# A change to a kernel

A Trainium2 kernel in raw Bass. Each change is traced through the code before it is run; then its result is given, and at the end why.

## The inputs

From the reference program:

~~~python
D_MODEL = 1024
BATCH = 1
SEQ = 256
DEPTH = 1
PLE_DIM = 256
EPS = 1e-6
RET_HEADS = 4
RET_DK = 128
RET_DV = 128
RET_CHUNK = 128
SWA_HEADS = 8
SWA_KV_HEADS = 2
SWA_GROUP = SWA_HEADS // SWA_KV_HEADS
SWA_HD = 64
WINDOW = 128
N_GROUPS = 4
EXPERTS_PER_GROUP = 8
N_EXPERTS = N_GROUPS * EXPERTS_PER_GROUP
EXPERT_FF = 256
TOP_K = 2
RET_QK = RET_HEADS * RET_DK
RET_V = RET_HEADS * RET_DV
SWA_Q = SWA_HEADS * SWA_HD
SWA_KV = SWA_KV_HEADS * SWA_HD
IN_SPLITS = (RET_QK, RET_QK, RET_V, RET_V, SWA_Q, SWA_KV, SWA_KV, D_MODEL, D_MODEL)
IN_WIDTH = sum(IN_SPLITS)
DEPTH_2 = 2
CTX_LEN = 256
GRID_W = 64
N_BRANCHES = 3
NA_HEADS = 8
NA_HEAD_DIM = 64
NA_WIDTH = NA_HEADS * NA_HEAD_DIM
NA_WIN_H = 8
NA_WIN_W = 16
GM_GROUPS = 4
GM_CHUNK = 128
GM_GROUP_DIM = 128
GM_WIDTH = GM_GROUPS * GM_GROUP_DIM
MLA_HEADS = 8
MLA_Q_RANK = 256
MLA_KV_RANK = 128
MLA_NOPE = 64
MLA_ROPE = 32
MLA_V = 64
MLA_QK = MLA_NOPE + MLA_ROPE
ROPE_AXIS_PAIRS = MLA_ROPE // 4
ROPE_THETA = 10000.0
def setup_inputs(seed=0):
    out = dict(first_inputs(seed))
    for name, value in second_inputs(seed + 1).items():
        if name != "x":
            out[name + "_2"] = value
    return out
def setup_inputs(seed=0):
    import zlib
    import numpy as np
    out = dict(_drawn_inputs(seed))
    spreads = {}
    factors = {'ret_gn_g': 3.67,
     'q_norm_g': 4.237,
     'k_norm_g': 4.325,
     'b_router_group': 3.081,
     'b_router_expert': 2.678,
     'ple_gate_norm_g': 8.0,
     'ple_norm_g': 6.32,
     'ctx_2': 3.168,
     'g_norm1_2': 8.0,
     'g_norm2_2': 5.313,
     'na_q_gain_2': 8.0,
     'na_k_gain_2': 8.0,
     'na_rpb_2': 43.308,
     'gm_ln_g_2': 8.0,
     'gm_ln_b_2': 8.0,
     'gm_b_s_2': 8.0,
     'mla_cq_gain_2': 8.0,
     'mla_ckv_gain_2': 8.0,
     'mla_w_uq_2': 2.936,
     'mla_q_gain_2': 8.0,
     'mla_k_gain_2': 8.0,
     'attn_sinks': 8.0}
    for name, (base, spread) in spreads.items():
        noise = np.random.default_rng([zlib.crc32(name.encode()), seed]).standard_normal(out[name].shape)
        drawn = base * np.exp(spread * noise) if base else spread * noise
        out[name] = jnp.asarray(drawn.astype(out[name].dtype))
    for name, factor in factors.items():
        out[name] = (out[name] * factor).astype(out[name].dtype)
    return out
~~~

## The kernel

This version passes the check below. Parts that the changes do not touch are left out, as marked.

~~~python
from contextlib import ExitStack
import numpy as np
import concourse.bass as bass
from concourse import mybir
F32 = mybir.dt.float32
F32R = mybir.dt.float32r
ALU = mybir.AluOpType
ACT = mybir.ActivationFunctionType
AX = mybir.AxisListType
P = 128
D = 1024
KD = D // P
S = 256
ST = S // P
EPS = 1e-6
NEG = -1e30
RET_H, RET_D = 4, 128
SWA_H, SWA_D, SWA_KV = 8, 64, 2
N_GROUPS, PER_GROUP, FF = 4, 8, 256
# ... lines 20 to 24 left out
MLA_H, MLA_QK, MLA_NOPE, MLA_ROPE, MLA_V = 8, 96, 64, 32, 64
FFN = 4 * D
HEADS = [h + kind * MLA_H for h in range(MLA_H) for kind in range(2)]
C1 = dict(rq=0, rk=512, rv=1024, rg=1536, sq=2048, sk=2560, sv=2688, gates=2816)
# ... lines 29 to 40 left out
N_VEC = _n
LC_G, LC_B, LC_WS, LC_BS, N_LC = 0, 512, 1024, 1536, 2048
RING = 3
SLOT = 2048
CHUNK = 1024
BUFS = 3
FIRST = 2
# ... lines 48 to 50 left out
ACC = 4
# ... lines 52 to 56 left out
LANES = P // LANE
ROUNDS = 12
TWO = (3, 5, 7, 9, 11)
# ... lines 60 to 64 left out
def experts_of(r):
    if r == 0:
        return list(range(LANES))
    first = LANES + 3 * (r - 1) - sum(x < r for x in TWO)
# ... lines 69 to 73 left out
class Plan:
    def __init__(self):
        self.blocks = []
        self.block_at = {}
        self.block_end = {}
        self.tiles = []
        self.tile_at = {}
        self.freed = {}
        self.read = {"act": 0, "dve": 0}
        self.chunks = []
        self.chunk_end = []
        self.chunk_tile = []
        self.parts = 0
        self.floor = 0
        self.floors = []
        self.banks = tuple(range(ACC))
        self.turn = 0
        self.bank_at = {}
        self.before = []
        self.last_on = {}
    def rotate(self, banks):
        self.banks = banks
        self.turn = len(self.tiles)
    def block(self, name, source, kt, cols):
        self.block_at[name] = len(self.blocks)
# ... lines 99 to 105 stand in the diff
        self.tile_at[name] = at
        self.tiles.append((name, reader))
        self.read[reader] += 1
        self.freed[name] = (reader, self.read[reader])
        if block is not None:
            self.block_end[block] = ("tile", len(self.tiles))
# ... lines 112 to 117 left out
    def fm(self, names, source, reader, behind=None):
        for i in range(0, len(names), 2):
            n = min(2, len(names) - i)
            name = "w_" + names[i]
            self.block(name, source[:, i * P:(i + n) * P], KD, n * P)
            for j in range(n):
                self.tile(names[i + j], reader)
                self.chunk(name, 0, KD, j * P, P, ("tile", len(self.tiles)), len(self.tiles))
                for extra in (behind or {}).get(i + j, []):
                    self.tile(*extra)
    def fm_half(self, names, source, reader):
        name = "w_" + names[0]
        self.block(name, source, KD // 2, 4 * P)
        for c in range(2):
            for j in range(2):
                self.tile(names[2 * c + j], reader)
            self.chunk(name, 0, KD // 2, c * 2 * P, 2 * P, ("tile", len(self.tiles)), len(self.tiles))
# ... lines 135 to 142 left out
        for hf in range(2):
# ... lines 144 to 149 left out
            end = ("part", self.parts) if q < 3 else ("tile", len(self.tiles))
# ... lines 151 to 153 left out
    def finish(self):
        need, last, land = [], 0, []
        for b, (name, *_) in enumerate(self.blocks):
            if b >= RING:
                kind, count = self.block_end[self.blocks[b - RING][0]]
                if kind == "tile":
                    last = max(last, count)
            land.append(last)
        last = 0
        for i, (b, *_) in enumerate(self.chunks):
            last = max(last, land[b], self.floors[i])
            if i >= BUFS:
                last = max(last, self.chunk_tile[i - BUFS])
            need.append(last)
# ... lines 168 to 179 stand in the diff
    first, n = {"q": (0, 4), "cq": (4, 2), "u": (6, 4 if l == 0 else 2)}[name]
    return {j: [(f"B{l}norm{first + j}", "act")] for j in range(n)}
def make_plan(t):
    plan = Plan()
    plan.tile("n_mix", "act")
    w = t["w_in"]
    at = lambda name, n=512: w[:, C1[name]:C1[name] + n]
    plan.fm(four("sq"), at("sq"), "act")
    plan.fm(["sk0", "sk1"], t["w_sk"], "act")
    plan.tm("sv", at("sv", P), ST, P, "act")
    plan.fm(four("rq"), at("rq"), "act", {j: [(f"hn1_{j}", "act")] for j in range(3)})
    plan.fm(four("rk")[0:2], at("rk")[:, 0:2 * P], "act")
# ... lines 192 to 209 stand in the diff
    plan.tile("router", "act")
    plan.chunk("w_router", 0, KD, 0, 36, ("tile", len(plan.tiles)), len(plan.tiles))
    plan.tile("logits", "dve")
    plan.n_before_moe = len(plan.blocks)
# ... lines 214 to 217 left out
        L = f"B{l}"
        tok = 2 * S if l == 0 else S
        w = t["w_in_2"][l]
        at = lambda name, n=512: w[:, C2[name]:C2[name] + n]
# ... lines 222 to 259 left out
def program(nc, t, out):
    plan = make_plan(t)
    ctx = ExitStack()
    with ctx:
# ... lines 264 to 270 left out
        def sem(name):
            return ctx.enter_context(nc.semaphore(name))
        X = sb("X", [P, KD, 2 * S])
# ... lines 274 to 276 left out
        A, AR = views("A", [P, 16384], "AR", [P, 16384])
        BR = sb("BR", [P, 4096])
        SQ = sb("SQ", [P, 2, 512])
        SCR, CR = views("SCR", [P, BUFS * 2 * CHUNK], "CR", [P, BUFS, 2, CHUNK])
        R = sb("R", [P, 2, 512])
        TMP = sb("TMP", [P, 2, 512])
        CST = sb("CST", [P, 3, P])
        VEC = sb("VEC", [P, N_VEC])
        LC = sb("LC", [P, N_LC])
        ROPE = sb("ROPE", [P, 2 * S + 2 * P])
        MOD = sb("MOD", [P, 2, 48, 2])
# ... lines 288 to 294 left out
        EPS_COL = VEC[:, 0:1]
# ... lines 296 to 302 left out
        NS = cut(4096, KD, 512)
        NS2 = cut(0, KD, 512)
        RQ, RK, RV, RG = cut(0, 4, S), cut(1024, 4, S), cut(2048, ST, 512), cut(3072, 4, S)
        QK, SV, YR, YS = cut(4096, 6, S), cut(5632, ST, P), cut(5888, 4, S), cut(6912, 4, S)
        RSM = cut(7936, 2, 384)
        BRET = BR[:, 0:1536].rearrange("p (h n) -> p h n", h=RET_H)
        BSWA = BR[:, 1536:3584].rearrange("p (h n) -> p h n", h=SWA_H)
        XS = cut(0, 2, KD * P).rearrange("p g (d n) -> p g d n", d=KD)
        YHI, YLO = AR[:, 2048:3072], AR[:, 3072:4096]
# ... lines 312 to 334 left out
        RX, at = {}, 0
# ... lines 336 to 354 left out
        loaded_in = sem("loaded_in")
        landed = [sem(f"weights_landed{i}") for i in range(RING)]
        loaded_x = sem("loaded_x")
        part_used, hi_done, lo_done = sem("part_used"), sem("chunk_high_done"), sem("chunk_split")
        norm_hi = sem("norm_high_done")
        summed = sem("squares_summed")
        tile_ready = sem("tile_ready")
        freed = {"act": sem("tile_freed_by_act"), "dve": sem("tile_freed_by_dve")}
        phase = {e: sem(f"phase_{e}") for e in ("pe", "act", "dve")}
# ... lines 364 to 370 stand in the diff
        scores_ready, negmax, exp_done, probs = (sem("scores_ready"), sem("negmax_ready"), sem("exp_done"),
                                                 sem("probs_ready"))
        pt_ready, pt_copied, o_ready, o_stored = (sem("pt_ready"), sem("pt_copied"), sem("o_ready"),
                                                  sem("o_stored"))
        branch_hi, branch_split = sem("branch_high"), sem("branch_split")
        merged, merged_hi, merged_split = sem("merged"), sem("merged_high"), sem("merged_split")
# ... lines 377 to 411 left out
        def lens(l):
            T = 2 * S if l == 0 else S
            return dict(
# ... lines 415 to 419 left out
                Y=BR[:, 0:KD * T].rearrange("p (k n) -> p k n", k=KD))
        KRB, KRF, KRG, KRM = PS[:, 4, :], PS[:, 5, :], A[:, 10240:10752], A[:, 10752:11264]
        def part(at, n, T):
# ... lines 423 to 428 left out
        def merged_parts(k, T):
            lo = 4096 if T == S else (8192 if k < 4 else 12288 - 4 * T)
            hi = 8192 if T == S else 4096
            return AR[:, hi + k * T:hi + k * T + T], AR[:, lo + k * T:lo + k * T + T]
# ... lines 433 to 447 left out
        def lane_weights(n, at):
            W, O = pair_lanes(n // 2), over_pair(n // 2)[:, n % 2 * CHUNK + at:n % 2 * CHUNK + at + 512]
# ... lines 450 to 474 left out
        def bank_of(name):
            return PS[:, plan.bank_at[name], :]
# ... lines 477 to 490 left out
        BANDS = ["rk2", "rk3", "rv", "rg0", "rg1", "rg2", "rg3"]
# ... lines 492 to 607 left out
        def _(gp):
# ... lines 609 to 641 left out
            for st in range(2):
                gp.dma_start(SCM[st], t["c_rows"][:, st * D:st * D + D]).then_inc(c_between, 16)
            gp.wait_ge(tile_ready, plan.tile_at["B0mix3"] + 1)
            for n in range(MOD_EARLY, MOD_TILES):
                load_mod(0, n)
            gp.wait_ge(tile_ready, plan.tile_at["B0out7"] + 1)
            gp.dma_start(BR[:, 2 * D:4 * D], t["c_rows"]).then_inc(c_again, 16)
# ... lines 649 to 653 left out
            gp.dma_start(BR[:, :], t["na_bias"][1]).then_inc(bias1_loaded, 16)
        @block.tensor
# ... lines 656 to 662 stand in the diff
                pe.drain().then_inc(phase["pe"], 1)
                for e in ("act", "dve"):
                    pe.wait_ge(phase[e], ph[0])
            def end_phase():
                ph[0] += 1
                pe.drain().then_inc(phase["pe"], 1)
            def open_tile(name):
                before = plan.before[plan.tile_at[name]]
                if before is not None:
                    reader, count = plan.freed[plan.tiles[before][0]]
                    pe.wait_ge(freed[reader], count)
                return bank_of(name)
            def weights(name):
                n = plan.block_at[name]
                _, _, kt, cols = plan.blocks[n]
                pe.wait_ge(landed[n % RING], 16 * (n // RING + 1))
                return ring[:, n % RING, 0:kt * cols].rearrange("p (k n) -> p k n", k=kt)
            def fm(W, tile, c0, M, rhs, kt, T):
                bank = open_tile(tile)
                for k in range(kt):
                    mm = pe.matmul(bank[0:M, 0:T], W[:, k, c0:c0 + M], rhs(k), start=(k == 0), stop=(k == kt - 1))
                mm.then_inc(tile_ready, 1)
            def split_weights():
                i = c["chunk"]
                c["chunk"] += 1
                pe.wait_ge(lo_done, i + 1)
                return chunk_views(i)[1:]
            def product(bank, w, x, k, start, stop, skip=False):
                (wh, wl), (xh, xl) = w, x
                pe.matmul(bank, wh, xh, start=start, stop=False, skip_group_check=skip)
                pe.matmul(bank, wh, xl, start=False, stop=False, skip_group_check=skip)
                return pe.matmul(bank, wl, xh, start=False, stop=stop, skip_group_check=skip)
            def fm3(tile, T, x=None):
# ... lines 696 to 703 stand in the diff
            def fm3_first(tiles, T):
                banks = [open_tile(tile) for tile in tiles]
                W = [split_weights() for _ in tiles]
                for k in range(KD):
                    pe.wait_ge(normed, waits.pop(0))
                    for bank, w in zip(banks, W):
                        mm = product(bank[:, 0:T], [part[:, k, :] for part in w], (HH[:, k, 0:T], HL[:, k, 0:T]),
                                     k, k == 0, k == KD - 1)
                        if k == KD - 1:
                            mm.then_inc(tile_ready, 1)
            opened = []
            def context_half(tile):
                bank, W = open_tile(tile), split_weights()
# ... lines 717 to 721 left out
            def other_half(tiles):
                for k in range(KD):
                    pe.wait_ge(normed, waits.pop(0))
# ... lines 725 to 729 left out
            def tm3(name, n, cols):
                banks = [open_tile(f"{name}{j}") for j in range(n)]
                for q in range(4):
                    W = split_weights()
# ... lines 734 to 743 left out
            def tm3_small(name, n, cols, bias=None):
                W = split_weights()
# ... lines 746 to 783 left out
            def attention_steps(units, L):
# ... lines 785 to 788 left out
                def scores(p):
# ... lines 790 to 797 left out
                    for u in us:
                        bank, bias = score_bank(u0 + u, L), units[u]["bias"]
# ... lines 800 to 802 left out
                def turn(p):
# ... lines 804 to 816 left out
                def values(p):
                    bank = value_bank(p0 + p, L)
                    pe.wait_ge(pt_copied, u0 + 2 * p + 2)
                    if L == "A" and p:
                        pe.wait_ge(o_stored, p0 + p)
                    elif p0 + p >= 2:
                        pe.wait_ge(o_stored, p0 + p - 1)
# ... lines 824 to 831 left out
            def attention(units, L):
                scores, turn, values = attention_steps(units, L)
# ... lines 834 to 836 left out
                for p in range(n_pairs):
                    turn(p)
                    if p + 2 < n_pairs:
                        scores(p + 2)
# ... lines 841 to 851 stand in the diff
                            if j % 2 == 0:
                                W = split_weights()
                            at = slice((j % 2) * P, (j % 2) * P + P)
                            for k in range(4):
                                if hf == 0 and j == 0:
                                    c["branch"] += 1
                                    pe.wait_ge(branch_split, c["branch"])
# ... lines 859 to 870 stand in the diff
            h_ready(1)
            fm3_first([f"sq{j}" for j in range(FIRST)], S)
            for j in range(FIRST, 4):
                fm3(f"sq{j}", S)
            for j in range(SWA_KV):
                fm3(f"sk{j}", S)
            tm3_small("sv", ST, P)
            for j in range(4):
                fm3(f"rq{j}", S)
                if j < 3:
                    head_sums([f"hn1_{j}"])
            for j in range(2):
                fm3(f"rk{j}", S)
            band_scores, band_turn, band_values = attention_steps(swa_units(), "A")
# ... lines 885 to 890 stand in the diff
                if name == "rv":
                    tm3("rv", ST, 512)
                else:
# ... lines 894 to 932 stand in the diff
            def embed(v):
# ... lines 934 to 954 left out
            W = split_weights()
# ... lines 956 to 1182 left out
        def _(act):
            ph = [0]
            c = dict(step=0, squares=0, rstd=0, hn=0, hnr=0, ml=0, unit=0, gate=0, x=0, chunk=0, scaled=0, merged=0)
            def next_phase():
                ph[0] += 1
                act.drain().then_inc(phase["act"], 1)
                for e in ("pe", "dve"):
                    act.wait_ge(phase[e], ph[0])
# ... lines 1191 to 1194 left out
            def split(name, most=10 ** 6):
                while c["chunk"] < min(plan.split_by[plan.tile_at[name]], most):
                    i = c["chunk"]
                    c["chunk"] += 1
                    b = plan.chunks[i][0]
                    act.wait_ge(landed[b % RING], 16 * (b // RING + 1))
                    if i >= BUFS:
                        kind, count = plan.chunk_end[i - BUFS]
                        act.wait_ge(tile_ready if kind == "tile" else part_used, count)
                    src, hi, _ = chunk_views(i)
                    act.activation(hi, src, ACT.Copy).then_inc(hi_done, 1)
            def bank(name):
# ... lines 1207 to 1214 stand in the diff
            def ln_exp():
                act.preload_act_table_set("natural_log_exp_and_others")
            def norm_square(k, src, sq, x_tiles=None):
                if x_tiles:
                    split(x_tiles(k))
# ... lines 1220 to 1230 stand in the diff
                        behind[k]()
                    for st in range(T // S):
                        at = slice(st * S, st * S + S)
                        c["scaled"] += 1
                        act.wait_ge(scaled, c["scaled"])
                        if shift is None:
                            act.activation(HH[:, k, at], where[:, k, at], ACT.Copy).then_inc(norm_hi, 1)
                        else:
                            act.activation(HH[:, k, at], where[:, k, at], ACT.Identity, bias=shift(st, k)
                                           ).then_inc(norm_hi, 1)
            def evacuate(name, dst, func=ACT.Copy, M=P, T=512):
                act.activation(dst, bank(name)[0:M, 0:T], func).then_inc(freed["act"], 1)
# ... lines 1243 to 1284 left out
            def merge(L, ys, Y, T):
                n = len(ys)
                def merged_high(k):
                    c["merged"] += 1
                    act.wait_ge(merged, c["merged"])
                    act.activation(merged_parts(k, T)[0], Y[:, k, 0:T], ACT.Copy).then_inc(merged_hi, 1)
                for b in range(n):
                    for hf in range(2):
                        if L == "B0" and b == 0 and hf:
# ... lines 1294 to 1299 stand in the diff
                                if L == "A" and b == 0:
                                    act.wait_ge(ret_done, j + 1)
                                act.activation(branch_parts(b, T)[0][:, j, :], ys[b][:, j, 0:T], ACT.Copy
                                               ).then_inc(branch_hi, 1)
                            if b or hf:
# ... lines 1305 to 1315 stand in the diff
            for j in range(4):
                evacuate(f"sq{j}", QK[:, j, :], T=S)
                if 1 <= j <= ST:
                    if j == 1:
                        act.wait_ge(loaded_c, 16)
                    act.activation(SC[:, j - 1, :], SC[:, j - 1, :], ACT.Silu).then_inc(silu_c, 1)
# ... lines 1322 to 1326 left out
            act.wait_ge(freed["act"], plan.freed[f"sk{SWA_KV - 1}"][1])
            qk = QK.rearrange("p j n -> p (j n)")
            for j in range(4):
                if j < 3:
                    act.activation(SQ[:, j % 2, :], qk[:, j * 512:j * 512 + 512], ACT.Square).then_inc(hn_sq, 1)
                evacuate(f"rq{j}", RQ[:, j, :], T=S)
                if j < 3:
                    if j == 2:
                        act.wait_ge(hn_done, 1)
                    inverse_root(f"hn1_{j}", R[:, 1 - j % 2, :], 1.0 / 64, 512).then_inc(hn_rstd, 1)
            c["hn"] = 3
# ... lines 1338 to 1343 stand in the diff
                if name == "rv":
                    for j in range(ST):
                        evacuate(f"rv{j}", RV[:, j, :])
                else:
                    evacuate(name, (RK if name[1] == "k" else RG)[:, int(name[2]), :], T=S)
                for u in (2 * p + 2, 2 * p + 3):
                    band_expo(u)
                if p:
# ... lines 1352 to 1377 stand in the diff
            norm_high(S, where=NS2, behind={2: lambda: copy_ple(0), 4: lambda: copy_ple(1)})
            act.activation(LT, bank("router")[0:36, 0:S], ACT.Identity, bias=SM[0:36, 256:257]).then_inc(freed["act"], 1)
            act.wait_ge(freed["act"], plan.freed["router"][1])
            act.nop().then_inc(logits_copied, 1)
# ... lines 1382 to 1388 left out
            act.activation(RX["gexp"], RX["gsub"], ACT.Exp).then_inc(router_exp, 1)
# ... lines 1390 to 1392 left out
            act.activation(RX["ratio"], RX["dist"], ACT.Exp).then_inc(router_exp, 1)
# ... lines 1394 to 1473 left out
            for l in range(2):
# ... lines 1475 to 1522 left out
                def square(n):
                    i = HEADS[n]
                    Ti = T if i < MLA_H else 512
                    M = MLA_QK if i < MLA_H else MLA_NOPE
# ... lines 1527 to 1529 left out
                    act.activation(SQ[0:M, n % 2, 0:Ti], bank(f"{L}raw{i}")[0:M, 0:Ti], ACT.Square).then_inc(ml_sq, 1)
                square(0)
                for n, i in enumerate(HEADS):
# ... lines 1533 to 1537 left out
                    inverse_root(f"{L}ss{i}", R[:, n % 2, 0:Ti], 1.0 / MLA_QK, Ti).then_inc(ml_rstd, 1)
# ... lines 1539 to 1541 left out
                next_phase()
                attention(mla_units(l), L, True)
                next_phase()
                merge(L, [b["YN"], b["U"], b["YM"]], b["Y"], T)
# ... lines 1546 to 1553 stand in the diff
                def up(g):
                    for j in range(GT):
# ... lines 1556 to 1562 left out
                        act.wait_ge(freed["act"], plan.freed[name][1])
# ... lines 1564 to 1575 left out
        def _(dve):
# ... lines 1577 to 1579 left out
            def next_phase():
                ph[0] += 1
                dve.drain().then_inc(phase["dve"], 1)
                for e in ("pe", "act"):
                    dve.wait_ge(phase[e], ph[0])
# ... lines 1585 to 1588 left out
            def split(name, most=10 ** 6):
                while c["chunk"] < min(plan.split_by[plan.tile_at[name]], most):
                    c["chunk"] += 1
                    dve.wait_ge(hi_done, c["chunk"])
                    src, hi, lo = chunk_views(c["chunk"] - 1)
                    dve.tensor_tensor(lo, src, hi, ALU.subtract).then_inc(lo_done, 1)
            def bank(name):
                split(name)
                dve.wait_ge(tile_ready, plan.tile_at[name] + 1)
                return bank_of(name)
# ... lines 1599 to 1611 left out
            def norm(n, src, dst, T, gain, r=0):
                wait_rstd()
                for k in range(n):
                    dve.scalar_tensor_tensor(out=dst(k), in0=src(k), scalar=gain(k), in1=R[:, r, 0:T],
                                             op0=ALU.mult, op1=ALU.mult).then_inc(normed, 1)
                c["normed"] += n
# ... lines 1618 to 1641 left out
            def norm_modulated(T, n, l, shift_tile, where=NS):
                norm_split(T, lambda st, k: MA[:, n, st, k:k + 1],
                           lambda st, k: MOD[:, l, shift_tile + k, st:st + 1], where)
# ... lines 1645 to 1683 left out
            def merge(L, ys, Y, T):
                n = len(ys)
                def merged_rest(k):
                    c["merged_hi"] += 1
                    dve.wait_ge(merged_hi, c["merged_hi"])
                    hi, lo = merged_parts(k, T)
                    dve.tensor_tensor(lo, Y[:, k, 0:T], hi, ALU.subtract).then_inc(merged_split, 1)
                for b in range(n):
                    for j in range(4):
# ... lines 1693 to 1697 left out
                                          ).then_inc(branch_split, 1)
                        if L == "B0" and b:
# ... lines 1700 to 1714 stand in the diff
                            dve.tensor_tensor(dst, SG[:, j, 0:T], ps, ALU.mult).then_inc(freed["dve"], 1)
                            own(name)
                            if b:
                                ins = dve.tensor_tensor(y, y, TMP[:, j % 2, 0:T], ALU.add)
                                if b == n - 1:
# ... lines 1720 to 1733 stand in the diff
                    return x.rearrange("p (t o) -> p t o", o=1).broadcast_to([P, ST, n])
                def priority(n):
                    return VEC[:, at + 8 - n:at + 8].rearrange("p (o e) -> p o e", o=1).broadcast_to([P, ST, n])
# ... lines 1737 to 1739 left out
                dve.tensor_copy(RX["logits"], bank("logits")[:, 0:36 * ST]).then_inc(freed["dve"], 1)
# ... lines 1741 to 1756 left out
                first, second = tiles("first", PER_GROUP), tiles("second", PER_GROUP)
# ... lines 1758 to 1838 left out
            def modulate_next(l):
                if c["mod"][l] == len(steps[l]):
                    return
                n, st = steps[l][c["mod"][l]]
# ... lines 1843 to 1860 left out
            def modulation_bias(l, n0, n1):
                b0 = VEC_AT["bmod"][0] + MOD_TILES * l
                for st in range(2):
                    last = n1 if l == 0 or st == 0 else min(n1, 2 * KD)
# ... lines 1865 to 1873 left out
            for j, name in enumerate(four("sq") + ["sk0", "sk1", "sv0", "sv1"]):
                split(name)
                if 2 <= j:
                    modulate_next(0)
            qk = QK.rearrange("p j n -> p (j n)")
            for i in range(3):
                split(f"hn1_{i}")
                dve.wait_ge(hn_rstd, i + 1)
                x = qk[:, i * 512:i * 512 + 512]
# ... lines 1883 to 1917 stand in the diff
                at = slice(j * 512, j * 512 + 512)
                dve.scalar_tensor_tensor(out=yr[:, at], in0=bank(name), scalar=-1.0 / RET_D, in1=yr[:, at],
# ... lines 1920 to 1929 stand in the diff
                                              op0=ALU.mult, op1=ALU.mult))
                dve.scalar_tensor_tensor(out=YR[:, hd, :], in0=YR[:, hd, :], scalar=vec("ret_b", hd),
                                         in1=RG[:, hd, :], op0=ALU.add, op1=ALU.mult).then_inc(ret_done, 1)
            YA = BR[:, 0:KD * S].rearrange("p (k n) -> p k n", k=KD)
            merge("A", [YR, YS], YA, S)
            for j in range(KD):
# ... lines 1936 to 1939 left out
                dve.tensor_tensor(X[:, j, 0:S], X[:, j, 0:S], bank(name)[:, 0:S], ALU.add).then_inc(freed["dve"], 1)
                own(name)
                c["x"] += 1
                dve.nop().then_inc(x_ready, 1)
# ... lines 1944 to 2038 left out
            for l in range(2):
# ... lines 2040 to 2119 left out
                def scale(n):
# ... lines 2121 to 2159 left out
                for j in range(KD):
                    split(f"{L}out{j}")
# ... lines 2162 to 2169 stand in the diff
                        dve.wait_ge(hid_sq, hid0 + g * GT + j + 1)
                        dve.wait_ge(hid_hi, hid0 + g * GT + j + 1)
                        hi, lo = hidden(g, j, T)
                        dve.tensor_tensor(lo, SQ[:, j % 2, 0:T], hi, ALU.subtract).then_inc(hid_ready, 1)
                    for j in range(GT):
                        name = f"{L}up{g * GT + j}"
                        split(name)
                        dve.wait_ge(freed["act"], plan.freed[name][1])
# ... lines 2178 to 2180 left out
                        dve.tensor_tensor(SQ[:, j % 2, 0:T], relu, relu, ALU.mult).then_inc(hid_sq, 1)
# ... lines 2182 to 2292 left out
        w_in=i["w_in"][0],
# ... lines 2294 to 2315 left out
~~~

## The check

Each version is built for the chip and then run in the instruction-level simulator with its race detector on. The run must end, and the outputs must be finite and agree with the reference within bounds. A version can fail by a data race, a semaphore race, a deadlock, NaN or inf, wrong values, a read of memory that it has not written, or a refusal by the build. The simulator fills memory that was never written with NaN and refuses most reads of bytes that still belong to an earlier tile.

## Change 1, to the kernel above

~~~diff
--- before.py
+++ after.py
@@ -99,7 +99,7 @@
         self.blocks.append((name, source, kt, cols))
     def tile(self, name, reader, block=None):
         at = len(self.tiles)
-        bank = self.banks[(at - self.turn) % len(self.banks)] if len(self.banks) < ACC else at % ACC
+        bank = self.banks[(at - self.turn) % len(self.banks)]
         self.bank_at[name] = bank
         self.before.append(self.last_on.get(bank))
         self.last_on[bank] = at
@@ -168,12 +168,20 @@
         self.split_by = [sum(n <= t for n in need) for t in range(len(self.tiles))]
 def four(name, j0=0):
     return [f"{name}{j0 + j}" for j in range(4)]
-def merge_blocks(plan, L, w_in, gates, w_o, T):
+def merge_blocks(plan, L, w_in, gates, w_o, T, behind=None):
     for b, w in enumerate(w_o):
         for hf in range(2):
             c = gates + b * D + hf * 512
-            plan.fm(four(f"{L}gate{b}{hf}"), w_in[:, c:c + 512], "act")
-            plan.fm_half(four(f"{L}o{b}{hf}"), w[:, hf * 512:hf * 512 + 512], "dve")
+            last = b == len(w_o) - 1 and hf == 1
+            if last:
+                plan.rotate(tuple(range(2 * ACC)))
+                plan.fm_half(four(f"{L}o{b}{hf}"), w[:, hf * 512:hf * 512 + 512], "dve")
+            plan.fm(four(f"{L}gate{b}{hf}"), w_in[:, c:c + 512], "act", behind if b == hf == 0 else None)
+            if b == hf == 0:
+                plan.rotate(tuple(range(ACC)))
+            if not last:
+                plan.fm_half(four(f"{L}o{b}{hf}"), w[:, hf * 512:hf * 512 + 512], "dve")
+    plan.rotate(tuple(range(ACC)))
 def out_blocks(plan, L, w):
     plan.fm([f"{L}out{j}" for j in range(KD)], w, "dve")
 def norms_behind(l, name):
@@ -192,18 +200,10 @@
     plan.rotate((0, 1))
     plan.fm(four("rk")[2:4], at("rk")[:, 2 * P:4 * P], "act")
     plan.tm("rv", at("rv"), ST, 512, "act")
-    plan.fm(four("rg"), at("rg"), "act")
-    plan.rotate(tuple(range(ACC)))
-    plan.tile("ret_s0", "dve")
-    for h in range(RET_H):
-        if h + 1 < RET_H:
-            plan.tile(f"ret_s{h + 1}", "dve")
-        plan.tile(f"ret_y{h}", "act")
-    for j in range(2):
-        plan.tile(f"ret_mean{j}", "dve")
-    for j in range(2):
-        plan.tile(f"ret_var{j}", "act")
-    merge_blocks(plan, "A", w, C1["gates"], [t["w_ret_o"], t["w_swa_o"]], S)
+    plan.fm(four("rg"), at("rg"), "act", {j: [(f"ret_s{j}", "dve"), (f"ret_y{j}", "act")] for j in range(RET_H)})
+    plan.rotate(tuple(range(2 * ACC)))
+    merge_blocks(plan, "A", w, C1["gates"], [t["w_ret_o"], t["w_swa_o"]], S,
+                 {0: [("ret_mean0", "dve"), ("ret_mean1", "dve")], 1: [("ret_var0", "act"), ("ret_var1", "act")]})
     out_blocks(plan, "A", t["w_out"])
     plan.tile("n_ffn", "act")
     plan.block("w_router", t["w_r"], KD, 36)
@@ -364,7 +364,7 @@
         act_step, dve_step = sem("act_step"), sem("dve_step")
         squares, rstd, scaled, normed = sem("squares"), sem("rstd"), sem("scaled"), sem("normed")
         silu_c, evac = sem("silu_c"), sem("evacuated")
-        masked = sem("ret_masked")
+        masked, gated = sem("ret_masked"), sem("ret_gate_ready")
         ret_done = sem("retention_done")
         centred, varsq = sem("ret_centred"), sem("ret_varsq")
         hn_sq, hn_rstd = sem("head_squares"), sem("head_rstd")
@@ -656,7 +656,6 @@
         def _(pe):
             ph = [0]
             c = dict(squares=0, summed=0, normed=0, evac=0, hn=0, ml=0, unit=0, merged=0, chunk=0, branch=0)
-            out_waits = []
             waits = []
             def next_phase():
                 ph[0] += 1
@@ -696,8 +695,6 @@
                 bank = open_tile(tile)
                 W = split_weights()
                 for k in range(KD):
-                    if out_waits:
-                        pe.wait_ge(merged_split, out_waits.pop(0))
                     rhs = x(k) if x else (HH[:, k, 0:T], HL[:, k, 0:T])
                     mm = product(bank[:, 0:T], [w[:, k, :] for w in W], rhs, k, k == 0, k == KD - 1)
                 mm.then_inc(tile_ready, 1)
@@ -841,11 +838,12 @@
                     if p:
                         values(p - 1)
                 values(n_pairs - 1)
-            def merge(L, n, T):
+            def merge(L, n, T, first=0):
                 for b in range(n):
                     yh, yl = branch_parts(b, T)
                     for hf in range(2):
-                        for j in range(4):
+                        last = b == n - 1 and hf == 1
+                        for j in range(4 if last else first if b == hf == 0 else 0, 4):
                             fm3(f"{L}gate{b}{hf}{j}", T)
                         for j in range(4):
                             bank = open_tile(f"{L}o{b}{hf}{j}")
@@ -859,12 +857,20 @@
                                 mm = product(bank[:, 0:T], [w[:, k, at] for w in W], (yh[:, k, :], yl[:, k, :]), k,
                                              k == 0, k == 3)
                             mm.then_inc(tile_ready, 1)
+                        for j in range(4 if last else 0):
+                            fm3(f"{L}gate{b}{hf}{j}", T)
             def project_out(L, T):
-                for j in range(KD):
-                    if j == 0:
-                        for k in range(KD):
-                            c["merged"] += 1
-                            out_waits.append(c["merged"])
+                banks = [open_tile(f"{L}out{j}") for j in range(FIRST)]
+                W = [split_weights() for _ in range(FIRST)]
+                for k in range(KD):
+                    c["merged"] += 1
+                    pe.wait_ge(merged_split, c["merged"])
+                    for bank, w in zip(banks, W):
+                        mm = product(bank[:, 0:T], [part[:, k, :] for part in w], merged_parts(k, T), k, k == 0,
+                                     k == KD - 1)
+                        if k == KD - 1:
+                            mm.then_inc(tile_ready, 1)
+                for j in range(FIRST, KD):
                     fm3(f"{L}out{j}", T, lambda k: merged_parts(k, T))
             pe.wait_ge(loaded_x, 48)
             norm_sums("n_mix", KD, ns(S), S)
@@ -885,6 +891,19 @@
             pe.wait_ge(loaded_in, 16 * 3)
             pe.wait_ge(freed["act"], plan.freed["rq3"][1])
             pe.wait_ge(hn_done, 3)
+            def ret_scores(hd):
+                if hd == 0:
+                    pe.wait_ge(freed["act"], plan.freed["rv1"][1])
+                bank = open_tile(f"ret_s{hd}")
+                pe.matmul(bank[:, 0:S], RK[:, hd, 0:P], RQ[:, hd, :], start=True, stop=True)
+                pe.matmul(bank[:, S:S + P], RK[:, hd, P:S], RQ[:, hd, P:S], start=True, stop=True
+                          ).then_inc(tile_ready, 1)
+            def ret_values(hd):
+                bank = open_tile(f"ret_y{hd}")
+                pe.wait_ge(masked, hd + 1)
+                pe.matmul(bank[:, 0:S], RV[:, 0, hd * P:hd * P + P], RSM[:, hd % 2, 0:S], start=True, stop=False)
+                pe.matmul(bank[:, P:S], RV[:, 1, hd * P:hd * P + P], RSM[:, hd % 2, S:S + P], start=False, stop=True
+                          ).then_inc(tile_ready, 1)
             band_scores(0)
             band_scores(1)
             for p, name in enumerate(BANDS):
@@ -894,39 +913,31 @@
                     fm3(name, S)
                 if p:
                     band_values(p - 1)
+                if name[1] == "g":
+                    ret_scores(p - 3)
                 band_turn(p)
                 if p + 2 < SWA_H:
                     band_scores(p + 2)
-            pe.wait_ge(freed["act"], plan.freed["rv1"][1])
-            def ret_scores(hd):
-                bank = open_tile(f"ret_s{hd}")
-                pe.matmul(bank[:, 0:S], RK[:, hd, 0:P], RQ[:, hd, :], start=True, stop=True)
-                pe.matmul(bank[:, S:S + P], RK[:, hd, P:S], RQ[:, hd, P:S], start=True, stop=True
-                          ).then_inc(tile_ready, 1)
-            ret_scores(0)
-            for hd in range(RET_H):
-                if hd + 1 < RET_H:
-                    ret_scores(hd + 1)
-                if hd == 0:
-                    band_values(SWA_H - 2)
-                    band_turn(SWA_H - 1)
-                bank = open_tile(f"ret_y{hd}")
-                pe.wait_ge(masked, hd + 1)
-                pe.matmul(bank[:, 0:S], RV[:, 0, hd * P:hd * P + P], RSM[:, hd % 2, 0:S], start=True, stop=False)
-                pe.matmul(bank[:, P:S], RV[:, 1, hd * P:hd * P + P], RSM[:, hd % 2, S:S + P], start=False, stop=True
-                          ).then_inc(tile_ready, 1)
-            band_values(SWA_H - 1)
-            pe.wait_ge(evac, 1)
+                if name[1] == "g":
+                    ret_values(p - 3)
             yr = YR.rearrange("p h n -> p (h n)")
+            fm3("Agate000", S)
+            band_values(SWA_H - 2)
+            band_turn(SWA_H - 1)
+            pe.wait_ge(freed["act"], plan.freed[f"ret_y{RET_H - 1}"][1])
             for j in range(2):
                 pe.matmul(open_tile(f"ret_mean{j}"), ONES, yr[:, j * 512:j * 512 + 512], start=True, stop=True
                           ).then_inc(tile_ready, 1)
+            fm3("Agate001", S)
+            band_values(SWA_H - 1)
             for j in range(2):
                 bank = open_tile(f"ret_var{j}")
                 pe.wait_ge(varsq, j + 1)
                 pe.matmul(bank, ONES, SQ[:, j, :], start=True, stop=True).then_inc(tile_ready, 1)
-            end_phase()
-            merge("A", 2, S)
+            fm3("Agate002", S)
+            pe.wait_ge(o_stored, SWA_H)
+            fm3("Agate003", S)
+            merge("A", 2, S, 4)
             project_out("A", S)
             norm_tail("n_ffn", ns(S, NS2), S)
             h_ready(1)
@@ -1207,8 +1218,11 @@
                 split(name)
                 act.wait_ge(tile_ready, plan.tile_at[name] + 1)
                 return bank_of(name)
-            def inverse_root(name, r, inv, T, M=P):
-                act.activation(r, bank(name)[0:M, 0:T], ACT.Ln, bias=VEC[0:M, 0:1], scale=inv
+            def inverse_root(name, r, inv, T, M=P, split_first=True):
+                if split_first:
+                    split(name)
+                act.wait_ge(tile_ready, plan.tile_at[name] + 1)
+                act.activation(r, bank_of(name)[0:M, 0:T], ACT.Ln, bias=VEC[0:M, 0:1], scale=inv
                                ).then_inc(freed["act"], 1)
                 act.wait_ge(freed["act"], plan.freed[name][1])
                 return act.activation(r, r, ACT.Exp, scale=-0.5)
@@ -1220,11 +1234,11 @@
                     c["x"] += 1
                     act.wait_ge(x_ready, c["x"])
                 act.activation(sq(k), src(k), ACT.Square).then_inc(squares, 1)
-            def norm(tile, n, src, sq, T, inv, x_tiles=None, r=0, k0=0):
+            def norm(tile, n, src, sq, T, inv, x_tiles=None, r=0, k0=0, split_first=True):
                 ln_exp()
                 for k in range(k0, n):
                     norm_square(k, src, sq, x_tiles)
-                inverse_root(tile, R[:, r, 0:T], inv, T).then_inc(rstd, 1)
+                inverse_root(tile, R[:, r, 0:T], inv, T, split_first=split_first).then_inc(rstd, 1)
             def norm_high(T, shift=None, where=NS, behind={}):
                 for k in range(KD):
                     if k in behind:
@@ -1294,6 +1308,10 @@
                             act.wait_ge(c_between, 32)
                             for st in range(2):
                                 act.activation(SCM[st], SCM[st], ACT.Silu).then_inc(silu_between, 1)
+                        last = b == n - 1 and hf == 1
+                        for j in range(4 if last else 0):
+                            split(f"{L}o{b}{hf}{j}")
+                            merged_high(j)
                         for j in range(4):
                             split(f"{L}gate{b}{hf}{j}")
                             if hf == 0:
@@ -1305,11 +1323,9 @@
                                 prev = f"{L}o{b if hf else b - 1}{1 - hf}{j}"
                                 act.wait_ge(freed["dve"], plan.freed[prev][1])
                             evacuate(f"{L}gate{b}{hf}{j}", SG[:, j, 0:T], ACT.Sigmoid, T=T)
-                            if b == n - 1 and hf:
-                                merged_high(j)
-                for j in range(4):
-                    split(f"{L}o{n - 1}1{j}")
-                    merged_high(4 + j)
+                            if last and j:
+                                merged_high(3 + j)
+                merged_high(7)
             act.wait_ge(loaded_x, 48)
             norm("n_mix", KD, lambda k: X[:, k, 0:S], lambda k: NS[:, k, 0:S], S, 1.0 / D)
             norm_high(S)
@@ -1338,6 +1354,7 @@
             for j in range(2):
                 evacuate(f"rk{j}", RK[:, j, :], T=S)
             band_expo, band_copy, band_store = attention_steps(swa_units(), "A")
+            split(BANDS[0])
             for u in range(2):
                 band_expo(u)
             for p, name in enumerate(BANDS):
@@ -1352,26 +1369,25 @@
                     band_store(p - 1)
                 for u in (2 * p, 2 * p + 1):
                     band_copy(u)
+                if name[1] == "g":
+                    act.activation(YR[:, p - 3, :], bank(f"ret_y{p - 3}")[:, 0:S], ACT.Copy).then_inc(freed["act"], 1)
+            split("Agate001")
             band_store(SWA_H - 2)
             for u in (2 * SWA_H - 2, 2 * SWA_H - 1):
                 band_copy(u)
-            for hd in range(RET_H):
-                act.activation(YR[:, hd, :], bank(f"ret_y{hd}")[:, 0:S], ACT.Copy).then_inc(freed["act"], 1)
-            band_store(SWA_H - 1)
-            act.drain().then_inc(evac, 1)
+            act.wait_ge(freed["act"], plan.freed["rg3"][1])
+            act.activation(RG, RG, ACT.Silu).then_inc(gated, 1)
             yr = YR.rearrange("p h n -> p (h n)")
             for j in range(2):
                 act.wait_ge(centred, j + 1)
                 act.activation(SQ[:, j, :], yr[:, j * 512:j * 512 + 512], ACT.Square).then_inc(varsq, 1)
+            ln_exp()
+            band_store(SWA_H - 1)
             for j in range(2):
                 inverse_root(f"ret_var{j}", R[:, j, :], 1.0 / RET_D, 512).then_inc(rstd, 1)
-            act.wait_ge(freed["act"], plan.freed["rg3"][1])
-            act.activation(RG, RG, ACT.Silu)
-            split("Agate000")
-            next_phase()
             act.dma_start(IOTA.rearrange("p g n -> p (g n)"), t["iota"]).then_inc(iota_loaded, 16)
             merge("A", [YR, YS], BR[:, 0:KD * S].rearrange("p (k n) -> p k n", k=KD), S)
-            norm("n_ffn", KD, lambda k: X[:, k, 0:S], lambda k: NS2[:, k, 0:S], S, 1.0 / D, lambda k: f"Aout{k}")
+            norm("n_ffn", KD, lambda k: X[:, k, 0:S], lambda k: NS2[:, k, 0:S], S, 1.0 / D, lambda k: f"Aout{min(k + 1, KD - 1)}")
             def copy_ple(v):
                 act.wait_ge(ple_ready, v + 1)
                 act.activation(PLT[v], PS[:, 4 + (v + 2) % 4, :], ACT.Copy).then_inc(ple_copied, 1)
@@ -1546,8 +1562,8 @@
                 if l == 0:
                     act.wait_ge(mod_used, MOD_TILES)
                 norm(f"{L}n2", KD, lambda k: X[:, k, 0:T], lambda k: NS2[:, k, 0:T], T, 1.0 / D,
-                     lambda k: f"{L}out{k}")
-                norm_high(T, lambda st, k: MOD[:, l, 24 + k, st:st + 1], NS2)
+                     lambda k: f"{L}out{min(k + 1, KD - 1)}", split_first=False)
+                norm_high(T, lambda st, k: MOD[:, l, 24 + k, st:st + 1], NS2, {4: lambda: split(f"{L}n2")})
                 if l == 0:
                     act.wait_ge(c_again, 16)
                     act.activation(SC2, SC2, ACT.Silu).then_inc(silu_again, 1)
@@ -1700,15 +1716,21 @@
                             for _ in range(3):
                                 modulate_next(0)
                     for hf in range(2):
-                        if L == "B0" and hf:
+                        last = b == n - 1 and hf == 1
+                        if L == "B0" and hf and not last:
                             for j in range(4):
                                 split(f"{L}gate{b}{hf}{j}")
-                                for _ in range(3 if b else 4):
+                                for _ in range(4):
                                     modulate_next(0)
+                        for j in range(4 if last else 0):
+                            split(f"{L}o{b}{hf}{j}")
+                            merged_rest(j)
+                            if L == "B0" or L == "A" and j % 2:
+                                modulate_next(0)
                         for j in range(4):
                             name = f"{L}o{b}{hf}{j}"
                             gate = f"{L}gate{b}{hf}{j}"
-                            split(name)
+                            split(gate if last else name)
                             dve.wait_ge(freed["act"], plan.freed[gate][1])
                             ps, y = bank(name)[:, 0:T], Y[:, hf * 4 + j, 0:T]
                             dst = y if b == 0 else TMP[:, j % 2, 0:T]
@@ -1720,14 +1742,13 @@
                                     c["merged"] += 1
                                     ins.then_inc(merged, 1)
                                     dve.wait_ge(merged, c["merged"])
-                                    if hf:
-                                        merged_rest(j)
+                                    if last and j:
+                                        merged_rest(3 + j)
                                 else:
                                     step(ins)
-                            if L == "A" and (j % 2 or not hf):
+                            if L == "A" and (j % 2 or not hf) and not last or L == "B0" and last:
                                 modulate_next(0)
-                for j in range(4):
-                    merged_rest(4 + j)
+                merged_rest(7)
             def route():
                 at = VEC_AT["priority"][0]
                 def per_tile(x, n):
@@ -1883,35 +1904,38 @@
                 dve.scalar_tensor_tensor(out=x, in0=x, scalar=vec("qn_g" if i < 2 else "kn_g"), in1=R[:, 1 - i % 2, :],
                                          op0=ALU.mult, op1=ALU.mult).then_inc(hn_done, 1)
             c["hn"] = 3
-            for name in four("rq") + four("rk")[0:2]:
+            for j, name in enumerate(four("rq") + four("rk")[0:2]):
                 split(name)
-                modulate_next(0)
+                if j < 3:
+                    modulate_next(0)
             band_maxima, band_normalise = attention_steps(swa_units(), "A")
+            split(BANDS[0])
+            dve.wait_ge(loaded_in, 16 * 3)
             for u in range(2):
                 band_maxima(u)
             for p, name in enumerate(BANDS):
+                for u in (2 * p, 2 * p + 1):
+                    band_normalise(u)
                 if name == "rv":
                     split("rv0")
                     split("rv1")
                 else:
                     split(name)
-                for u in (2 * p, 2 * p + 1):
-                    band_normalise(u)
+                if name[1] == "g":
+                    hd = p - 3
+                    ps = bank(f"ret_s{hd}")
+                    if hd >= 2:
+                        dve.wait_ge(tile_ready, plan.tile_at[f"ret_y{hd - 2}"] + 1)
+                    dve.tensor_tensor(RSM[:, hd % 2, :], BRET[:, hd, :], ps[:, 0:384], ALU.mult).then_inc(masked, 1)
+                    dve.wait_ge(masked, hd + 1)
+                    dve.nop().then_inc(freed["dve"], 1)
                 for u in (2 * p + 2, 2 * p + 3):
                     band_maxima(u)
-                for _ in range(1 if p < 2 else 3 if name == "rv" else 0):
+                for _ in range(4 if name == "rv" else 1 if name[1] == "g" else 0):
                     modulate_next(0)
             for u in (2 * SWA_H - 2, 2 * SWA_H - 1):
                 band_normalise(u)
-            dve.wait_ge(loaded_in, 16 * 3)
-            for hd in range(RET_H):
-                name = f"ret_s{hd}"
-                ps = bank(name)
-                if hd >= 2:
-                    dve.wait_ge(tile_ready, plan.tile_at[f"ret_y{hd - 2}"] + 1)
-                dve.tensor_tensor(RSM[:, hd % 2, :], BRET[:, hd, :], ps[:, 0:384], ALU.mult).then_inc(masked, 1)
-                dve.wait_ge(masked, hd + 1)
-                dve.nop().then_inc(freed["dve"], 1)
+            split("Agate001")
             yr = YR.rearrange("p h n -> p (h n)")
             for j in range(2):
                 name = f"ret_mean{j}"
@@ -1920,10 +1944,9 @@
                                          op0=ALU.mult, op1=ALU.add).then_inc(freed["dve"], 1)
                 own(name)
                 dve.nop().then_inc(centred, 1)
-            split("Agate000")
-            next_phase()
-            split("Agate000")
+            split("Agate003")
             wait_rstd(2)
+            dve.wait_ge(gated, 1)
             for hd in range(RET_H):
                 r = R[:, hd // 2, (hd % 2) * S:(hd % 2) * S + S]
                 step(dve.scalar_tensor_tensor(out=YR[:, hd, :], in0=YR[:, hd, :], scalar=vec("ret_g", hd), in1=r,
@@ -2162,8 +2185,8 @@
                     if j >= 2:
                         add_square(j - 1, T, NS2)
                     residual(f"{L}out{j}", j, 16)
+                norm_modulated(T, 1, l, 24, NS2)
                 split(f"{L}n2")
-                norm_modulated(T, 1, l, 24, NS2)
                 hid0 = FFN // P * l
                 def up(g):
                     def rest(j):
~~~

### Trace

1. The diff, in order.
- `tile`: the bank is always counted from `turn`.
- `merge_blocks`: extra tiles go behind the first gates, the last half puts o before gate, and the rotation uses 8 banks.
- `make_plan`: `ret_s{j}` and `ret_y{j}` follow `rg{j}` on banks 0 and 1. `ret_mean` and `ret_var` go behind `Agate000` and `Agate001`.
- Semaphores: `gated` is new, the `evac` uses go, and one phase is removed on three engines.
- PE: `merge` gets `first`, `project_out` interleaves two banks, and the `ret_s` and `ret_y` matmuls move into the BANDS loop.
- ACT: `inverse_root` gets `split_first`, merge order changes, `ret_y` copies enter the BANDS loop, and SiLU of RG increments `gated`.
- DVE: merge order changes, `band_normalise` moves ahead of `split`, masking enters the BANDS loop before `band_maxima`, modulation counts move, and `n2` is split after its norm.

2. Banks in the BANDS region. With `rotate((0, 1))` the tiles get: rk2→0, rk3→1, rv0→0, rv1→1, rg0→0, ret_s0→1, ret_y0→0, rg1→1, ret_s1→0, ret_y1→1, and so on to ret_y3→1. Does ret_s0 overwrite rv1? `open_tile` takes `before` = rv1 and waits `freed["act"]`, and `ret_scores(0)` waits for the same count. ret_y0 waits for rg0 freed. These are closed by `plan.before`.

3. Banks after `rotate(tuple(range(2 * ACC)))`: gate000→0, mean0→1, mean1→2, gate001→3, var0→4, var1→5, gate002→6, gate003→7. The band attention also uses higher banks through `score_bank` and `value_bank`, whose lines are left out. Before mean1, PE waits for `ret_y3` freed. ACT frees it after `band_expo(14)` and `band_expo(15)`, so the scores are consumed by then. Before var0, `values(7)` has waited `pt_copied` for all 16 units. Before gate003 there is `pe.wait_ge(o_stored, SWA_H)`. The printed waits fit. The exact bank of the last transposes against mean1 is not printed.

4. RSM reuse. It has 2 slots. For hd=2, DVE waits `tile_ready` of ret_y0 before rewriting slot 0, and for hd=3 it waits for ret_y1. `masked` counts 1 to 4, incremented by DVE alone. BRET is loaded under `loaded_in` ≥ 48, and that wait now precedes the loop. Closed.

5. Chunk schedule, which governs `split`. In `finish`, chunk i has need ≥ `chunk_tile[i - BUFS]` with BUFS = 3, and `split_by[t]` counts the chunks with need ≤ t. An `fm` chunk is recorded with `len(self.tiles)` straight after its tile and before the `extra` tiles. Let g be the index of rg0. Then ret_s0 = g+1, ret_y0 = g+2, rg1 = g+3. The chunk of rg0 has `chunk_tile` = g+1. The chunks run rv q0, q1, q2, q3, rg0, rg1, rg2, rg3. The chunk three after rg0's is rg3's, so its need is at least g+1.

6. Can something raise rg3's need beyond g+1? Its block is `w_rg2`. A ring slot is 2048 columns and an `fm` pair is 8×256 = 2048. An rv half of 4×512 is also 2048, so rv takes two blocks by its `for hf in range(2)`. The block three back from `w_rg2` is the first rv half, which ends no later than g. `floors` comes from `self.floor`, which starts at 0. The printed make_plan from its start to rg never sets it, and `rotate` does not either; the body of `chunk` is left out. So need = g+1, and rg3's chunk is outside `split_by[g]` but inside `split_by[g+1]`.

7. DVE trip p=3, name rg0. It runs `band_normalise(6)` and `band_normalise(7)`, then `split("rg0")`, then `ps = bank("ret_s0")`. That `bank` calls `split("ret_s0")`, which performs `dve.wait_ge(hi_done, c["chunk"])` for the chunk of rg3. Only after this and the mask does `band_maxima(8)` follow, with `band_maxima(9)`.

8. Who increments `hi_done` for that chunk? Only ACT's `split`. ACT trip p=3 runs `evacuate("rg0", ...)`, whose `bank` splits up to `split_by[g]`, without rg3's chunk. Then `for u in (2 * p + 2, 2 * p + 3): band_expo(u)` gives u = 8, 9. Next come `band_store(2)`, `band_copy(6)`, `band_copy(7)` and lastly `bank("ret_y0")`. That last call is the first with a split bound of at least g+1. ACT never calls `split("ret_s0")`.

9. Does `band_expo(8)` depend on `band_maxima(8)`? The exponent uses the negated maximum, and the semaphores `negmax_ready` and `exp_done` are declared for this exchange. The step's body is left out, but an exponent shifted by the maximum cannot precede it. The earlier maxima on DVE at p=2 cover u = 6, 7 only. ACT's queue is strict FIFO by the Trainium skill's PSUM page ("Engine vs sequencer instructions"), so the later split cannot overtake the waiting exponent.

10. The cycle is therefore: DVE waits `hi_done` of rg3's chunk, which ACT issues behind `band_expo(8)`. That waits for the negated maximum of unit 8, which DVE issues behind the `hi_done` wait. Could PE break it? PE issues ret_s0 and scores(5), then waits for `masked` ≥ 1, and PE increments neither `hi_done` nor the maxima. Was the same call harmless before? The old DVE masking came after all `band_maxima`, and ACT then reached `ret_y0` without needing any maximum. The neighbouring pattern `hn1_{j}` is safe because ACT's `inverse_root` splits that same tile before DVE's result is needed.

11. Remaining places. For `gated`, one increment meets one wait, and `yr` centring is ordered by `centred`. `project_out` opens out0 and out1 and takes two of three chunk buffers. Merge's last half calls `merged_high` 0–3, then 4–6 within j=1–3, then 7, and DVE's `merged_rest` matches. ACT's n2 `split` sits at the start of k=4, and the DVE norm does not need that chunk first. None of these is met before step 10.

12. Weighing: the cycle at p=3 depends only on program order and the plan's counts, so it holds on every schedule. It comes well before the merge. The remaining doubt is an unseen split inside ACT's attention step or an unseen floor. The forecast is that the run stops with DVE and ACT waiting on each other.

Verdict before the run: it deadlocks (chance of passing: 12 in 100).

### Result

The version deadlocked.

~~~text
DeadlockException: Deadlock detected!
simulate(): machine quiescent with 15 timeline(s) still parked — deadlock:
  Core 0: ACT waits for DVE, DVE waits for ACT.
  Core 0: ACT is stuck at I-12758 (EventSemaphore, just before kernel.py:1269): negmax_ready (Sem132) is 8 and must be >= 9. DVE I-16253 (TensorScalarPtr, kernel.py:1674) would add 1, but comes 4 instructions after I-16245, where DVE is stuck; 103 more instructions would add to it.
  Core 0: DVE is stuck at I-16245 (TensorTensor, kernel.py:1610): chunk_high_done (Sem106) is 22 and must be >= 23. ACT I-12775 (Activation, kernel.py:1216) would add 1, but comes 12 instructions after I-12758, where ACT is stuck; 305 more instructions would add to it.
  Core 0: PE is stuck at I-1537 (Matmult, kernel.py:904): ret_masked (Sem124) is 0 and must be >= 1. DVE I-16247 (TensorTensor, kernel.py:1929) would add 1, but comes 1 instruction after I-16245, where DVE is stuck; 3 more instructions would add to it.
  Core 0: PL is stuck at I-558 (DMACopy, kernel.py:613): w_mod_used (Sem216) is 6 and must be >= 7. DVE I-16261 (EventSemaphore, just before kernel.py:1681) would add 1, but comes 9 instructions after I-16245, where DVE is stuck;
~~~

## Trying a fix

Step 10's cycle: DVE needs chunk_high_done 23 (rg3's chunk), ACT needs negmax_ready 9 (unit 8). ACT must split ret_s{hd} before band_expo. The same slip recurs: DVE's split("Agate003") needs Ao000's second chunk, while ACT's merge waits for ret_done first; ACT must split that earlier too.

~~~diff
--- before.py
+++ after.py
@@ -1364,4 +1364,6 @@
                 else:
                     evacuate(name, (RK if name[1] == "k" else RG)[:, int(name[2]), :], T=S)
+                if name[1] == "g":
+                    split(f"ret_s{p - 3}")
                 for u in (2 * p + 2, 2 * p + 3):
                     band_expo(u)
@@ -1386,4 +1388,5 @@
             for j in range(2):
                 inverse_root(f"ret_var{j}", R[:, j, :], 1.0 / RET_D, 512).then_inc(rstd, 1)
+            split("Agate003")
             act.dma_start(IOTA.rearrange("p g n -> p (g n)"), t["iota"]).then_inc(iota_loaded, 16)
             merge("A", [YR, YS], BR[:, 0:KD * S].rearrange("p (k n) -> p k n", k=KD), S)
~~~

At ret_s0 to ret_s3 the added split waits only for the matching rg tile, which PE finishes without the next maxima. The split of Agate003 waits for Agate002, which PE runs after ret_var1 and without ret_done. Both cycles therefore open, and no buffer or count of chunks changes. The risk left is a fault hidden so far: a bank of the band attention against ret_mean1 or Agate001, or the reordered merge, whose left-out lines cannot be checked. Chance of passing: 77 in 100.

The patched version deadlocked.

~~~text
DeadlockException: Deadlock detected!
simulate(): machine quiescent with 44 timeline(s) still parked — deadlock:
  core 0 I-12873: parked on SemWait { wait: SyncWait { sync_type: semaphore, id: 111, ant_name: Some("tile_freed_by_act"), wait_mode: sem_ge_imm, wait_value: Some(33), wait_reg: None }, receive_overhead_ns: 8 }
  core 0 I-12875: parked on DeviceAcquire { device: Engine { engine: Activation, component: WAIT_STAGE }, role: OTHER, parts: DeviceParts { mask: 65535, mode: 0 } }
  core 0 I-12877: parked on DeviceAcquire { device: Engine { engine: Activation, component: WAIT_STAGE }, role: OTHER, parts: DeviceParts { mask: 65535, mode: 0 } }
  core 0 I-12879: parked on DeviceAcquire { device: Engine { engine: Activation, component: WAIT_STAGE }, role: OTHER, parts: DeviceParts { mask: 65535, mode: 0 } }
[cut]
~~~

### A second try, on top of the first

The first fault is gone, and one that it hid shows; the message is cut, but its top line parks on tile_freed_by_act at 33. Counting "act" tiles in plan order gives ret_y3 30, Agate000 31, Agate001 32, ret_var0 33, ret_var1 34. ACT frees in another order: after ret_y3 it runs inverse_root for ret_var0, whose own increment makes 31, then waits for 33. The gates are evacuated only in merge, behind that wait and behind ret_done. The change set this off by placing ret_var0 and ret_var1 behind Agate001 in the plan. A repair has to make counts and evacuation order agree. Reassigning the four counts does so: 31 and 32 for the variances, 33 and 34 for the gates. PE's tile order stays, and moving two Sigmoid evacuations before the variances is unnecessary.

~~~diff
--- before.py
+++ after.py
@@ -205,4 +205,7 @@
     merge_blocks(plan, "A", w, C1["gates"], [t["w_ret_o"], t["w_swa_o"]], S,
                  {0: [("ret_mean0", "dve"), ("ret_mean1", "dve")], 1: [("ret_var0", "act"), ("ret_var1", "act")]})
+    freed_order = ["ret_var0", "ret_var1", "Agate000", "Agate001"]
+    counts = sorted(plan.freed[name] for name in freed_order)
+    plan.freed.update(zip(freed_order, counts))
     out_blocks(plan, "A", t["w_out"])
     plan.tile("n_ffn", "act")
~~~

ACT's wait after each variance now equals its own increments, and Agate002 and Agate003 keep 35 and 36. PE's open_tile and DVE's merge read the same table, so they wait for the true evacuations of Agate000 and Agate001. Tile indices, banks and chunks stay. The DVE frees already follow plan order. The risk left lies after this point: a bank shared with the band attention, the IOTA load without the phase barrier, or memory reuse in the reordered merge. Chance of passing: 77 in 100.

The patched version passed the check.

The pass confirms both cures together, on the simulator and not on a chip. Agate003's split was not tested alone, and its cycle assumes no raised floor in left-out `chunk` lines. In the first try, "ACT must split" is false twice: a bare `tile_ready` wait on DVE, or a smaller bound than Agate003 there, would also do. Its "waits only for the matching rg tile" leaves out one wait: `split` on ACT also waits for the chunk's weights to land. The price is that ACT splits ahead of the exponents, and waits for Agate002 before `merge`.

## Why change 1 failed

The deciding rule comes from the code: DVE's `split` waits for ACT's `hi_done`, and each engine runs in order, so a split on DVE may not precede anything that ACT needs before its matching split. Before the change, the masking stood after all `band_maxima`.

The second rule: `plan.freed` counts a reader's tiles in plan order, while the semaphore counts that reader's actual order. A wait for one's own increment therefore never ends when tiles earlier in the plan are evacuated only behind that wait and no tiles later in the plan have made up the count. Before the change, the variance tiles stood ahead of the gates in both orders.

A chip would hang too: both lie in real semaphore waits, and the Trainium skill's PSUM page calls the ScalarE and VectorE queues strict FIFO.

The trace in hindsight. The trace's forecast was right, for the right cause. Steps 5 to 10 decided it: rg3's chunk, the early split through `bank("ret_s0")`, and `band_expo(8)` behind the missing maximum. Step 9 rested on the left-out attention body and step 6 on left-out parts of `chunk`; the result agrees with both assumptions. Step 11 passed over two things: the `inverse_root` wait on `plan.freed["ret_var0"]`, a second deadlock that the first try's run showed, and DVE's `split("Agate003")` ahead of `ret_done`. The first try mended the latter and missed the former. The patched version has neither.

To carry over. When a tile read moves earlier in an engine's program, check which weight chunks its `bank` call now splits, and whether the other engine reaches the matching split without needing anything issued behind that read. For a shared `freed` count, compare plan order with the reader's actual order.
